# A change to a kernel

A Trainium2 kernel in raw Bass. Each change is traced through the code before it is run; then its result is given, and at the end why.

## The inputs

From the reference program:

~~~python
D_MODEL = 1024
BATCH = 1
SEQ = 1024
DEPTH = 1
CHUNK = 64
GDN_HEADS = 4
GDN_DK = 128
GDN_DV = 128
GDN_CONV = 4
SWA_Q_HEADS = 8
SWA_KV_HEADS = 2
SWA_HEAD_DIM = 64
WINDOW = 128
WIN_CHUNKS = WINDOW // CHUNK
D_MIX = GDN_HEADS * GDN_DV + SWA_Q_HEADS * SWA_HEAD_DIM
GDN_QKV = 2 * GDN_HEADS * GDN_DK + GDN_HEADS * GDN_DV
GDN_Z = GDN_HEADS * GDN_DV
SWA_Q = SWA_Q_HEADS * SWA_HEAD_DIM
SWA_KV = SWA_KV_HEADS * SWA_HEAD_DIM
D_PROJ = GDN_QKV + GDN_Z + 2 * GDN_HEADS + SWA_Q + 2 * SWA_KV
N_GROUPS = 4
EXPERTS_PER_GROUP = 4
N_EXPERTS = N_GROUPS * EXPERTS_PER_GROUP
TOP_K = 2
D_EXPERT = 256
EPS = 1e-6
kernel_name = "hybrid_gdn_swa_sink_hier_moe"
_drawn_inputs = setup_inputs
def setup_inputs(seed: int = 0) -> dict:
    key = jax.random.key(seed)
    ks = jax.random.split(key, 20)
    f32 = jnp.float32
    nrm = lambda k, shape, s: jax.random.normal(k, shape, f32) * s
    dt = jnp.exp(jax.random.uniform(ks[4], (DEPTH, GDN_HEADS), f32, np.log(1e-3), np.log(1e-1)))
    return {
        "x": jax.random.normal(ks[0], (BATCH, SEQ, D_MODEL), f32),
        "attn_norm_g": 1.0 + nrm(ks[1], (DEPTH, D_MODEL), 0.02),
        "w_in": nrm(ks[2], (DEPTH, D_MODEL, D_PROJ), D_MODEL ** -0.5),
        "conv_w": nrm(ks[3], (DEPTH, GDN_CONV, GDN_QKV), GDN_CONV ** -0.5),
        "gdn_a_log": jnp.log(jax.random.uniform(ks[5], (DEPTH, GDN_HEADS), f32, 1.0, 16.0)),
        "gdn_dt_bias": dt + jnp.log(-jnp.expm1(-dt)),
        "gdn_out_norm_g": 1.0 + nrm(ks[6], (DEPTH, GDN_DV), 0.02),
        "swa_q_norm_g": 1.0 + nrm(ks[7], (DEPTH, SWA_HEAD_DIM), 0.02),
        "swa_k_norm_g": 1.0 + nrm(ks[8], (DEPTH, SWA_HEAD_DIM), 0.02),
        "swa_sinks": nrm(ks[9], (DEPTH, SWA_Q_HEADS), 0.5),
        "w_out": nrm(ks[10], (DEPTH, D_MIX, D_MODEL), D_MIX ** -0.5),
        "ffn_norm_g": 1.0 + nrm(ks[11], (DEPTH, D_MODEL), 0.02),
        "w_group": nrm(ks[12], (DEPTH, D_MODEL, N_GROUPS), D_MODEL ** -0.5),
        "b_group": nrm(ks[13], (DEPTH, N_GROUPS), 0.01),
        "w_expert": nrm(ks[14], (DEPTH, D_MODEL, N_EXPERTS), D_MODEL ** -0.5),
        "b_expert": nrm(ks[15], (DEPTH, N_EXPERTS), 0.01),
        "w_gate_up": nrm(ks[16], (DEPTH, N_EXPERTS, D_MODEL, 2 * D_EXPERT), D_MODEL ** -0.5),
        "w_down": nrm(ks[17], (DEPTH, N_EXPERTS, D_EXPERT, D_MODEL), D_EXPERT ** -0.5),
    }
def setup_inputs(seed=0):
    import zlib
    import numpy as np
    out = dict(_drawn_inputs(seed))
    spreads = {}
    factors = {'attn_norm_g': 2.721,
     'gdn_out_norm_g': 13.13,
     'swa_q_norm_g': 8.0,
     'swa_k_norm_g': 8.0,
     'swa_sinks': 8.0,
     'b_group': 64.0,
     'b_expert': 64.0,
     'ffn_norm_g': 8.0}
    for name, (base, spread) in spreads.items():
        noise = np.random.default_rng([zlib.crc32(name.encode()), seed]).standard_normal(out[name].shape)
        drawn = base * np.exp(spread * noise) if base else spread * noise
        out[name] = __import__('jax').numpy.asarray(drawn.astype(out[name].dtype))
    for name, factor in factors.items():
        out[name] = (out[name] * factor).astype(out[name].dtype)
    return out
~~~

## The kernel

This version passes the check below. Parts that the changes do not touch are left out, as marked.

~~~python
from collections import namedtuple
from contextlib import ExitStack
import numpy as np
import concourse.bass as bass
from concourse import mybir
F32 = mybir.dt.float32
I32 = mybir.dt.int32
ALU = mybir.AluOpType
ACT = mybir.ActivationFunctionType
AX_X = mybir.AxisListType.X
P = 128
EPS = 1e-6
# ... lines 13 to 15 left out
KD = D // P
# ... lines 17 to 33 left out
GROUPS, EPG, NE, DE = 4, 4, 16, 256
# ... lines 35 to 39 left out
RING = 4
# ... lines 41 to 53 left out
def build(nc, x, x_turned, attn_norm_g, w_in, conv_w, a_log, dt_bias, out_norm_g, q_norm_g, k_norm_g, sinks,
          w_out, ffn_norm_g, b_group, b_expert, w_router, w_gate_up, w_down, out, dbg=None):
    with ExitStack() as ctx:
        def sb(name, shape, dt=F32):
            return ctx.enter_context(nc.sbuf_tensor(name, [P] + shape, dt))
# ... lines 59 to 107 left out
        V, S = V_S[:, 0:H, :], V_S[:, H:2 * H, :]
# ... lines 109 to 116 left out
        def part(*shape, early=False):
# ... lines 118 to 127 left out
        ring = [(part(KD, 2 * DE), part(DE // P, D)) for _ in range(RING - 1)]
        left, more = part(D), part(D)
        og, es, e1, e2, scratch = [part(NT, GROUPS, early=True) for _ in range(5)]
        gmax, m1, m2 = [part(NT, early=True) for _ in range(3)]
        ex = part(NT, GROUPS + 1, early=True)
        both_picks = part(NT, GROUPS, EPG, early=True)
        picks_of, prod_of = [part(TOPK, NT, NE, early=True) for _ in range(2)]
        pick1, pick2 = [picks_of[:, c].rearrange("p t (g e) -> p t g e", g=GROUPS) for c in range(TOPK)]
        prod = prod_of[:, 0].rearrange("p t (g e) -> p t g e", g=GROUPS)
        cum = part(NT, NE, early=True)
        prefer, prefer_i = part(GROUPS, early=True), part(GROUPS, early=True).bitcast(I32)
        rank = part(AHEAD, NE)
        rank_of, expert_of, mod_of, comb_of, gate_of, by_row, gate_by_row = [part(TOPK, NT) for _ in range(7)]
        past_ranks = part(TOPK, NT, RANKS)
        iota_e, steps_f = part(NE), part(RANKS)
        iota_i = part(P).bitcast(I32)
        iota_f, row_f = part(P), part(TOPK, NT)
        upper_strict = part(P)
        over = part(NE, RANKS - 2)
        spill_of, spill_to = part(NE), part(NE)
        past = part(SPILL, NE)
        texp_f, base_f, comb_f = part(SPILL), part(SPILL), part(SPILL)
        texp = part(SPILL).bitcast(I32)
        full_f, powers, half_f = part(NE + 1), part(NE + 1), part(NE)
        full, third = part(1).bitcast(I32), part(1).bitcast(I32)
        gate_h, in_row, same = part(2 * NE), part(1), part(2, P)
        table = part(2, P)
        row_d, gate_d = part(SPILL), part(SPILL)
        none, to_f = part(2 * NE), part(2 * NE)
        slot_rows, half_slots, spill_slots = [part(n).bitcast(I32) for n in (NE, 2 * NE, SPILL)]
# ... lines 158 to 193 left out
        pm = [ctx.enter_context(nc.psum_tensor(f"pm{i}", [P, 512], F32)) for i in range(8)]
        def heads(bank, n=P):
# ... lines 196 to 202 left out
        F = sems("ssx_ready rstd_ready rstd_spread hT_ready chunk_done chunk_copied halo_ready conv_step"
                 " tap_ready conv_done tanh_ready qkvT_ready swa_squared swa_gained qkn_ready u_ready"
# ... lines 205 to 210 left out
                 " xm_ready ss2_ready hm_ready hm_turned hT2_ready quarters_done quarters_ready logits_done lg_ready back_step late_step")
        R = sems("iotas route_step exp_in exp_out picks counts hots gate_hots rows_summed gates_summed rows_ready halves_ready"
                 " table_ready ready texp_ready spill_ready", "route_")
        A = sems("exp_in exp_out picks ranked rank_ready hots", "ahead_")
        M = sems("turned hT_ready gu_done tanh_ready glu_step glu_ready glu_turned glu_copied down_done y_ready", "slots_")
        gathered = [ctx.enter_context(nc.semaphore(f"gathered{b}")) for b in range(IN)]
        half_gathered = [ctx.enter_context(nc.semaphore(f"half_gathered{b}")) for b in range(HIN)]
        y_moved = [ctx.enter_context(nc.semaphore(f"y_moved{b}")) for b in range(OUT)]
        half_moved = [ctx.enter_context(nc.semaphore(f"half_moved{b}")) for b in range(HOUT)]
        w1_loaded, w2_loaded = [[ctx.enter_context(nc.semaphore(f"{n}{b}")) for b in range(RING)]
                                for n in "w1_loaded w2_loaded".split()]
        def uses(p, n):
# ... lines 223 to 241 stand in the diff
        def run_tiles(start, front, body, late, eng):
            start(0)
            front(0)
            body(0, 1, None, 2)
            for i in range(1, NT - 2):
                body(i, i + 1, i - 1, i + 2)
            body(NT - 2, NT - 1, NT - 3, None)
            body(NT - 1, None, NT - 2, None)
            late(NT - 1)
        @block.sync
        def _(sp):
            sp.dma_start(xt[:, :], x[0, 0:P, :]).then_inc(L.x_loaded, 16)
            sp.dma_start(xT[:, :, :], x_turned[0]).then_inc(L.xT_loaded, 16)
            def load_w(c):
                c0, n = CHUNKS[c]
                k = 0
                if c < 2:
                    k = KD // 2
                    sp.dma_start(w_sb[:, 0:k, c0:c0 + n],
                                 w_in[0, 0:k * P, c0:c0 + n].rearrange("(k p) n -> p k n", p=P)).then_inc(half_w_loaded[c], 16)
                sp.dma_start(w_sb[:, k:, c0:c0 + n],
                             w_in[0, k * P:, c0:c0 + n].rearrange("(k p) n -> p k n", p=P)).then_inc(w_loaded[c], 16)
            load_w(0)
            def load_rest(t):
                load_w(1)
                load_w(2)
                load_x(1)
                for c in range(3, NC_):
                    load_w(c)
                sp.dma_start(wo_sb[:, :, :], w_out[0].rearrange("(k p) n -> p k n", p=P)).then_inc(wo_loaded, 16)
            def load_x(t):
                if later(t):
                    sp.wait_ge(F.ssx_ready, t)
                    sp.dma_start(xt[:, :], x[0, bass.ts(t, P), :]).then_inc(L.x_loaded, 16)
                    sp.wait_ge(F.hT_ready, 2 * t)
# ... lines 277 to 283 stand in the diff
                if i >= RING:
                    sp.wait_ge(M.down_done, product(i - RING, FIRST))
                sp.dma_start(ring[i % RING][1],
                             w_down[0, ORDER[i]].rearrange("(k p) n -> p k n", p=P)).then_inc(w2_loaded[i % RING], 16)
            def store(t):
                sp.wait_ge(B.xm_ready, 2 * t + 2)
                sp.dma_start(out[0, bass.ts(t, P), :], xr).then_inc(L.mid_stored, 16)
                sp.wait_ge(B.hm_ready, t + 1)
                rows_ = h_last if t == NT - 2 else y_mix[:, :]
                sp.dma_start(h_mid[bass.ts(t, P), :], rows_).then_inc(L.mid_stored, 16)
            def body(t, nx, pv, nn):
                if nn is not None:
                    load_x(nn)
                if nx is None:
                    sp.wait_ge(F.chunk_done, 6 * NT)
                    for i in range(RING - 1):
# ... lines 300 to 303 left out
                sp.wait_ge(B.p_turned, t + 1)
                if nx is None:
                    sp.wait_ge(L.mid_stored, 32 * t)
                    sp.wait_ge(B.hm_turned, 2 * t)
                sp.dma_start(xr, x[0, bass.ts(t, P), :]).then_inc(L.xr_loaded, 16)
            run_tiles(lambda t: None, load_rest, body, store, sp)
            sp.wait_ge(B.out_done, 2 * NT)
            load_gate_up(RING - 1)
            load_down(RING - 1)
            for i in range(RING, NE):
                load_gate_up(i)
                load_down(i)
            sp.wait_ge(R.ready, 1)
            spilled = sp.value_load(full[0:1, 0:1], min_val=0, max_val=2 ** (NE + 1) - 1)
            sp.wait_ge(L.mid_stored, 32 * NT)
            for i in range(NE - OUT, NE):
                sp.wait_ge(y_moved[i % OUT], 32 * uses(i, OUT))
            for u in range(2 * NE - HOUT, 2 * NE):
                sp.wait_ge(half_moved[u % HOUT], 32 * uses(u, HOUT))
            with sp.If(spilled > 2 ** NE - 1):
# ... lines 324 to 330 stand in the diff
                    sp.dma_start(ring[0][1], w_down[0, bass.ds(e, 1)].rearrange("o (k p) n -> p (o k) n", p=P)
                                 ).then_inc(w2_loaded[0], 16)
                for i in range(NE + SPILL - OUT, NE + SPILL):
                    sp.wait_ge(y_moved[i % OUT], 32 * uses(i, OUT))
        @block.tensor
        def _(pe):
            def mm(o_, l_, r_, start=True, stop=True):
                return pe.matmul(o_, lhsT=l_, rhs=r_, start=start, stop=stop, skip_group_check=True)
            def turn(o_, in_):
                return pe.transpose(o_, in_, ident[:, :])
            def keep_busy(bank, n):
# ... lines 342 to 348 left out
            def project(t, c, ks=range(KD)):
                c0, n = CHUNKS[c]
                if ks[0] == 0:
                    if c < 2:
                        pe.wait_ge(F.hT_ready, 2 * t + 1 + c)
# ... lines 354 to 359 left out
                if c < 2 and t == 0:
                    for k0 in (0, KD // 2):
                        if k0:
                            pe.wait_ge(w_loaded[c], 16)
                            pe.wait_ge(F.hT_ready, 2)
# ... lines 365 to 368 left out
                elif c < 3:
                    for h in range(H):
                        for k in ks:
                            if c == h == 0 and k == KD // 2:
                                pe.wait_ge(F.hT_ready, 2 * t + 2)
# ... lines 374 to 395 left out
            def out_half(t, n, ks=range(KD), first=0, last=KD - 1):
                for k in ks:
                    ins = mm(late_banks(t)[n][:, :], yT[:, k, :], wo_sb[:, k, n * 512:(n + 1) * 512], k == first, k == last)
                if ks[-1] == last:
# ... lines 400 to 406 left out
            def logits(t):
                for k in range(KD):
                    if k % 4 == 0:
                        pe.wait_ge(B.hT2_ready, 2 * t + 1 + k // 4)
                    q = k % 4 * QUARTER
                    ins = mm(late_banks(t)[0][q:q + QUARTER, 0:P], w_rt[:, k, :], hT2[:, k, :], k < 4, k > 3)
                ins.then_inc(B.quarters_done, 1)
            def sum_logits(t):
                pe.wait_ge(B.quarters_ready, t + 1)
                mm(late_banks(t)[0][:, P:P + NL], lg_sums[:, :], pick_sums[:, :]).then_inc(B.logits_done, 1)
# ... lines 417 to 472 left out
            def late(t):
# ... lines 474 to 478 left out
                logits(t)
                sum_logits(t)
                rows_ahead()
            def body(t, nx, pv, nn):
# ... lines 483 to 486 left out
                def ahead(c, ks=range(KD)):
                    if nx is not None:
                        project(nx, c, ks)
                ahead(1)
                if nx is None:
                    window_rows(pv)
                elif pv is not None:
# ... lines 494 to 518 left out
                elif pv is not None:
                    out_half(pv, 1)
                ahead(2)
# ... lines 522 to 535 left out
                for l in range(n):
                    if l:
                        pe.wait_ge(B.x_updated, 5 * t + l)
                    else:
                        pe.wait_ge(B.aT_ready, t + 1)
                    if l < n - 1:
                        pe.wait_ge(B.aTm_ready, 5 * t + l + 1)
                        for h in range(H):
                            for c in HALVES:
                                ins = mm(pm[3][c, h * CH:(h + 1) * CH], aTm[c, l % 2, h, 0:CH], Xd[c, h, :])
                    else:
                        for h in range(H):
                            ins = mm(pm[3][HI, h * CH:(h + 1) * CH], a10T[:, h, :], Xd[LO, h, :])
                    ins.then_inc(B.y_done, 1)
# ... lines 550 to 568 stand in the diff
                            pe.wait_ge(B.lg_ready, t if nx is not None else t - 1)
                        for g in range(GRP):
                            turn(pm[6][:, g * P:(g + 1) * P],
                                 qkn[:, KVH * g:KVH * g + KVH, :].rearrange("p h d -> p (h d)"))
                        turn(pm[7][:, 0:P], qkn[:, QH:QH + KVH, :].rearrange("p h d -> p (h d)")).then_inc(B.swa_turned, 1)
                        pe.wait_ge(B.r_ready, t + 1)
                        for h in range(H):
                            ins = turn(pm[4][:, h * P:(h + 1) * P], qkvT[:, h, :])
# ... lines 577 to 583 stand in the diff
                        pe.wait_ge(B.p_ready, t + 1)
                        for h in range(QH):
                            ins = turn(pm[6 + h // 4][:, (h % 4) * P:(h % 4 + 1) * P], scores(t)[:, h, :])
                        ins.then_inc(B.p_turned, 1)
                        ahead(5, range(0, 4))
                    pe.wait_ge(B.y_copied, 6 * t + l + 1)
                    if l:
                        pe.wait_ge(B.xT_updated, 6 * t + l)
                    if l < n - 1:
                        for h in range(H):
                            for c in HALVES:
                                if l < n - 2 or c == LO:
                                    ins = mm(pm[2][c, h * CH:(h + 1) * CH], XTd[c, h, :], Yd[c, h, :])
                    else:
                        for h in range(H):
                            ins = mm(pm[2][:, h * P:(h + 1) * P], qkvT[:, h, :], S[:, h, :])
                    ins.then_inc(B.z_done, 1)
                    if l == n - 2:
                        pe.wait_ge(B.qkT_ready, t + 1)
                    if l >= n - 2:
                        for h in range(H):
                            if l < n - 1:
                                for c in HALVES:
                                    ins = mm(pm[5][c, h * CH:(h + 1) * CH], Yd[c, h, :], XTd[c, h, :])
# ... lines 608 to 613 stand in the diff
                        for g in range(GRP):
                            for kv, half in ((0, 0), (1, 1), (0, 1), (1, 0)):
                                keys = kWin[kv * DH:(kv + 1) * DH, 0:3:1 + half, :]
                                if half == 0:
                                    keys = kWin[kv * DH:(kv + 1) * DH, 0:2, :]
                                ins = mm(pm[6 + kv][half * CH:(half + 1) * CH, g * P:(g + 1) * P],
                                         qT[kv * DH:(kv + 1) * DH, g, half * CH:(half + 1) * CH], keys)
                        ins.then_inc(B.scores_done, 1)
                pe.wait_ge(B.pT_ready, t + 1)
                pe.wait_ge(B.vWin_ready, t + 1)
                for h in range(QH):
# ... lines 625 to 629 left out
                if nx is None:
                    sum_logits(pv)
# ... lines 632 to 638 left out
                ahead(5, range(4, KD))
# ... lines 640 to 666 left out
            def add_gates(first, last):
                for i, u in enumerate((EARLY_HOTS + LATE_HOTS)[first:last]):
# ... lines 669 to 712 left out
            def weights(i):
                return (0, NE // RING + i - NE) if i >= NE else (i % RING, i // RING)
            def turn_rows(i):
                pe.wait_ge(gathered[i % IN], 16 * uses(i, IN))
                if i == NE:
                    pe.wait_ge(M.y_ready, added(i - 1, RIGHT))
                if i:
                    pe.wait_ge(M.hT_ready, rows_copied(i, 0) - 2)
                for k in range(KD):
                    ins = turn(pm[k // 4][:, (k % 4) * P:(k % 4 + 1) * P], hg[i % IN][:, k * P:(k + 1) * P])
                ins.then_inc(M.turned, 1)
            def turn_halves(i):
                def products(c):
                    u = 2 * i + c
                    pe.wait_ge(half_gathered[u % HIN], 16 * uses(u, HIN))
                    for k in range(4):
                        ins = turn(pm[c][:, k * P:(k + 1) * P], hg_half[u % HIN][:, k * P:(k + 1) * P])
                    return ins
                if_filled_both(i, pm[0:2], lambda c: None, products, M.turned)
            def gate_up(i):
                w, n = weights(i)
                bank = pm[2 + i % 2]
# ... lines 735 to 747 stand in the diff
            def gate_up_halves(i):
                w, n = weights(i)
# ... lines 750 to 756 stand in the diff
                        for d, half in enumerate(HALVES):
                            both = ring[w][0][:, k, :].rearrange("p (a n) -> p a n", a=2)[:, :, d * P:(d + 1) * P]
                            ins = mm(pm[6 + c][half, 0:2 * P], rows_, both, k == 0, k == KD - 1)
# ... lines 760 to 773 stand in the diff
                for k in range(DE // P):
                    ins = mm(down_bank(i, n)[:, :], gluT[i % 2][:, k, :], ring[w][1][:, k, n * 512:(n + 1) * 512], k == 0, k == 1)
                ins.then_inc(M.down_done, 1)
            def down_half(i, c):
# ... lines 778 to 784 stand in the diff
                    pe.wait_ge(R.table_ready, 1)
                def products():
                    for k in range(DE // P):
                        for n, half in enumerate(HALVES):
                            ins = mm(bank[half, :], gluT_half[c][:, k, :], ring[w][1][:, k, n * 512:(n + 1) * 512], k == 0, k == 1)
                    return ins
                if_filled(i, c, bank, products, M.down_done)
# ... lines 792 to 827 stand in the diff
                    gate_up(i)
                    turn_glu(i)
                    down(i, 0)
                    down(i, 1)
        @block.scalar
        def _(act):
            def square_x(t):
                act.wait_ge(L.x_loaded, 16 * t + 16)
                act.activation(pT[:, :, :], xt[:, :].rearrange("p (k n) -> p k n", n=P), ACT.Square,
                               accum_out=fs[:, 0:1]).then_inc(F.ssx_ready, 1)
            def copy_chunk(t, c):
# ... lines 839 to 877 left out
            def silu(t):
                act.wait_ge(F.conv_done, t + 1)
                act.activation(ctmp[:, :, :], cv[:, :, :], ACT.Tanh).then_inc(F.tanh_ready, 1)
# ... lines 881 to 926 left out
            def body(t, nx, pv, nn):
                def ahead(c):
                    if nx is not None:
                        copy_chunk(nx, c)
                ahead(0)
                ahead(1)
# ... lines 933 to 945 left out
                ahead(2)
                for l in range(len(LEVELS)):
# ... lines 948 to 965 left out
                    if l == 3:
                        ahead(3)
# ... lines 968 to 970 left out
                    if l == 4:
# ... lines 972 to 976 left out
                        ahead(4)
# ... lines 978 to 982 left out
                ahead(5)
# ... lines 984 to 1013 left out
                square_x(t)
                load_consts()
            def gate_hot(u):
                act.activation(hot_gate[u], hot_row[u], ACT.Copy,
                               scale=gate_by_row[:, u // NT, u % NT:u % NT + 1]).then_inc(R.gate_hots, 1)
            run_tiles(start, front, body, late, act)
            act.wait_ge(A.hots, TOPK * AHEAD + 1)
            for u in EARLY_HOTS:
                gate_hot(u)
            act.wait_ge(R.exp_in, 1)
            act.activation(ex[:, AHEAD:NT, :], ex[:, AHEAD:NT, :], ACT.Exp).then_inc(R.exp_out, 1)
            act.wait_ge(R.hots, len(LATE_HOTS) + 1)
# ... lines 1026 to 1065 stand in the diff
                    copy_glu(i)
        @block.vector
        def _(v):
            def stepper(sem, t, per, more=0):
                count = [0]
                def step(ins):
                    count[0] += 1
                    ins.then_inc(sem, 1)
                    v.wait_ge(sem, per * t + more + count[0])
                return step, count
            def rsqrt(step, y, a, tmp, src, scale, plus=None):
# ... lines 1077 to 1180 left out
            class Front:
# ... lines 1182 to 1197 left out
                def copy_hT(self):
# ... lines 1199 to 1202 left out
                    for b in range(2):
                        v.tensor_tensor(hT[:, 4 * b:4 * b + 4, :], xT[:, 4 * b:4 * b + 4, :],
                                        pm[2][:, 0:P].unsqueeze(1).broadcast_to([P, 4, P]), ALU.mult).then_inc(F.hT_ready, 1)
# ... lines 1206 to 1244 left out
                def silu(self):
                    v.wait_ge(F.tanh_ready, self.t + 1)
# ... lines 1247 to 1325 left out
            def body(t, nx_, pv_, nn_):
# ... lines 1327 to 1391 left out
                for l in range(len(LEVELS)):
# ... lines 1393 to 1418 left out
                    elif l == len(LEVELS) - 1:
                        v.tensor_scalar(XT[LO, :, CH:P], heads(pm[5], CH)[LO], -1.0, None, ALU.mult).then_inc(B.xT_updated, 1)
                    if t == NT - 2:
# ... lines 1422 to 1425 left out
                        elif l == 3:
                            route_first(0, AHEAD)
                        elif l == 4:
                            route_second(0, AHEAD, A.exp_in)
                        elif l == 5:
                            picks_ahead()
                    if not nx:
# ... lines 1433 to 1435 left out
                        elif l == 3:
                            scores_less_top()
                            pv.add_x(1)
                        elif l == 4:
# ... lines 1440 to 1525 left out
            run_tiles(start, front, body, late, v)
            v.wait_ge(B.lg_ready, NT)
            step = route_step
            def rows_of(row, n, to):
                step(v.tensor_scalar(none[:, 0:n], row, 0.0, 4096.0, ALU.is_equal, ALU.mult))
                step(v.scalar_tensor_tensor(to_f[:, 0:n], row, -1.0, none[:, 0:n], ALU.add, ALU.add))
                return v.tensor_copy(to[:, 0:n], to_f[:, 0:n])
            def half_rows_of(row, n, to):
                step(v.tensor_scalar(none[:, 0:n], row, 0.0, 8192.0, ALU.is_equal, ALU.mult))
                step(v.scalar_tensor_tensor(to_f[:, 0:n], row, 2.0, none[:, 0:n], ALU.mult, ALU.add))
                step(v.tensor_scalar(to_f[:, 0:n], to_f[:, 0:n], in_row, None, ALU.add))
                return v.tensor_copy(to[:, 0:n], to_f[:, 0:n])
# ... lines 1538 to 1544 stand in the diff
            route_groups(AHEAD, NT - AHEAD)
            route_first(AHEAD, NT - AHEAD)
            route_second(AHEAD, NT - AHEAD, R.exp_in)
            route_picks(AHEAD, NT - AHEAD).then_inc(R.picks, 1)
            v.wait_ge(R.picks, 1)
            route_experts(AHEAD, NT - AHEAD)
            v.wait_ge(R.counts, 1)
            route_rows(AHEAD, NT - AHEAD, pm[1][:, 0:(NT - AHEAD) * NE].rearrange("p (t e) -> p t e", e=NE))
            for c in range(TOPK):
                for t in range(AHEAD, NT):
                    row_hots(c, t).then_inc(R.hots, 1)
            v.wait_ge(R.rows_summed, 1)
# ... lines 1557 to 1574 left out
            copy_rows(0)
# ... lines 1576 to 1588 left out
                step(v.scalar_tensor_tensor(comb_f, comb_f, float(NE), texp_f, ALU.mult, ALU.add))
                step(v.tensor_scalar(texp_f, texp_f, NE - 0.5, 1000.0, ALU.is_gt, ALU.mult))
                tt(comb_f, comb_f, texp_f, ALU.add)
                for j in range(0, SPILL, 4):
                    n = min(4, SPILL - j)
                    tt(sel_eq[:, 0:n, :], iota_f.unsqueeze(1).broadcast_to([P, n, P]), over_last(comb_f[:, j:j + n], P),
                       ALU.is_equal)
                    for src, dst in ((0, row_d), (1, gate_d)):
                        tt(sel_in[:, 0:n, :], sel_eq[:, 0:n, :], table[:, src:src + 1, :].broadcast_to([P, n, P]), ALU.mult)
                        step(v.tensor_reduce(dst[:, j:j + n], sel_in[:, 0:n, :], AX_X, ALU.add))
                rows_of(row_d, SPILL, spill_slots).then_inc(R.spill_ready, 1)
            by_half = gain2.rearrange("p (d k) -> p k d", d=2).unsqueeze(3).broadcast_to([P, 4, 2, CH])
# ... lines 1601 to 1625 stand in the diff
                gate = table[:, 1, ORDER[i]:ORDER[i] + 1] if i < NE else gate_d[:, i - NE:i - NE + 1]
                v.wait_ge(y_moved[i % OUT], 32 * uses(i, OUT) - 16)
                v.wait_ge(M.down_done, product(i, n))
                v.scalar_tensor_tensor(y, down_bank(i, n)[:, :], gate, y, ALU.mult, ALU.add).then_inc(M.y_ready, 1)
            def add_half(i, c):
                u, e = 2 * i + c, NE * c + ORDER[i]
                v.wait_ge(half_moved[u % HOUT], 32 * uses(u, HOUT) - 16)
                v.wait_ge(M.down_done, product(i, FIRST + c))
                bank = (pm[5], pm[2 + i % 2])[c]
# ... lines 1635 to 1670 stand in the diff
                    copy_rows(i)
                    swiglu(i)
                    add_out(i, 0)
                    add_out(i, 1)
        @block.gpsimd
        def _(g):
            made = ctx.enter_context(nc.semaphore("pool_made"))
            count = [0]
            def step(ins):
                count[0] += 1
                ins.then_inc(made, 1)
# ... lines 1682 to 1736 left out
            def body(t, nx, pv, nn):
# ... lines 1738 to 1749 left out
                if t == NT - 2:
                    g.wait_ge(F.hT_ready, 2 * NT)
# ... lines 1752 to 1783 left out
            def gather(i):
                if i >= IN:
                    g.wait_ge(gathered[i % IN], 16 * uses(i - IN, IN))
                    g.wait_ge(M.turned, nth(i - IN))
                g.indirect_dma_start(hg[i % IN], None, h_mid, slots(i),
                                     bounds_check=T - 1, oob_is_err=False).then_inc(gathered[i % IN], 16)
            def gather_half(i, c):
                u = 2 * i + c
                if u >= HIN:
                    g.wait_ge(half_gathered[u % HIN], 16 * uses(u - HIN, HIN))
                    g.wait_ge(M.turned, nth(i - HIN // 2, c + 1))
# ... lines 1795 to 1813 left out
            def scatter(i):
                g.wait_ge(M.y_ready, added(i, RIGHT))
                g.indirect_dma_start(out[0], slots(i), yo[i % OUT], None,
                                     bounds_check=T - 1, oob_is_err=False).then_inc(y_moved[i % OUT], 16)
            def scatter_half(i, c):
                u = 2 * i + c
                g.wait_ge(M.y_ready, added(i, FIRST + c))
# ... lines 1821 to 1828 left out
                gather_half(i, 0)
                gather_half(i, 1)
            spilled = g.value_load(full[0:1, 0:1], min_val=0, max_val=2 ** (NE + 1) - 1)
            g.wait_ge(R.gates_summed, 1)
            for i in range(NE + 1):
                if i < NE:
                    gather_base(i)
                    for c in range(2):
                        gather_base_half(i, c)
                if i + IN < NE:
                    gather(i + IN)
# ... lines 1840 to 1849 stand in the diff
                    g.wait_ge(half_moved[u % HOUT], 32 * uses(u, HOUT))
                for i in range(NE - OUT, NE):
                    g.wait_ge(y_moved[i % OUT], 32 * uses(i, OUT))
                for i in range(NE, NE + SPILL):
                    gather(i)
                    gather_base(i)
                    scatter(i)
_INS = ["x", "x_turned", "attn_norm_g", "w_in", "conv_w", "gdn_a_log", "gdn_dt_bias", "gdn_out_norm_g", "swa_q_norm_g",
        "swa_k_norm_g", "swa_sinks", "w_out", "ffn_norm_g", "b_group", "b_expert", "w_router",
        "w_gate_up", "w_down"]
def laid_out(inputs):
# ... lines 1861 to 1880 left out
~~~

## The check

Each version is built for the chip and then run in the instruction-level simulator with its race detector on. The run must end, and the outputs must be finite and agree with the reference within bounds. A version can fail by a data race, a semaphore race, a deadlock, NaN or inf, wrong values, a read of memory that it has not written, or a refusal by the build. The simulator fills memory that was never written with NaN and refuses most reads of bytes that still belong to an earlier tile.

## Change 1, to the kernel above

~~~diff
--- before.py
+++ after.py
@@ -223,19 +223,18 @@
             return p // n + 1
         def nth(i, c=0):
             return 3 * i + c + 1 if i < NE else 2 * NE + i + 1
+        def gated(i, c=0):
+            return 3 * i + (3, 1, 2)[c] if i == NE - 1 else nth(i, c)
         def rows_copied(i, c=0):
             return 4 * i + c + 2 if i < NE else 2 * NE + 2 * i + 2
         def product(i, part):
-            if i == NE - 1:
-                return 4 * i + part + 1
-            return 4 * i + (1, 3, 4, 2)[part] if i < NE else 2 * NE + 2 * i + part + 1
-        def added(i, part):
-            if i == NE - 1:
-                return 4 * i + part + 1
-            return 4 * i + (1, 3, 4, 2)[part] if i < NE else 2 * NE + 2 * i + part + 1
+            if i >= NE - 2:
+                return 4 * i + ((1, 4, 3, 2), (3, 4, 1, 2))[i - NE + 2][part] if i < NE else 2 * NE + 2 * i + part + 1
+            return 4 * i + (1, 3, 4, 2)[part]
+        added = product
         LEFT, RIGHT, FIRST, SECOND = range(4)
         def down_bank(i, n):
-            return pm[0] if i == NE - 1 and n else pm[4]
+            return pm[1 - n] if i == NE - 1 else pm[4]
         block = ctx.enter_context(nc.Block())
         def later(t):
             return not isinstance(t, int) or t > 0
@@ -277,7 +276,7 @@
                     sp.dma_start(xT[:, :, :], x_turned[t]).then_inc(L.xT_loaded, 16)
             def load_gate_up(i):
                 if i >= RING:
-                    sp.wait_ge(M.gu_done, nth(i - RING, 2))
+                    sp.wait_ge(M.gu_done, gated(i - RING, 2))
                 sp.dma_start(ring[i % RING][0],
                              w_gate_up[0, ORDER[i]].rearrange("(k p) n -> p k n", p=P)).then_inc(w1_loaded[i % RING], 16)
             def load_down(i):
@@ -324,7 +323,7 @@
                 sp.wait_ge(R.texp_ready, 1)
                 for j in range(SPILL):
                     e = sp.value_load(texp[0:1, j:j + 1], min_val=0, max_val=NE - 1)
-                    sp.wait_ge(M.gu_done, nth(NE + j) - 1)
+                    sp.wait_ge(M.gu_done, gated(NE + j) - 1)
                     sp.dma_start(ring[0][0], w_gate_up[0, bass.ds(e, 1)].rearrange("o (k p) n -> p (o k) n", p=P)
                                  ).then_inc(w1_loaded[0], 16)
                     sp.wait_ge(M.down_done, product(NE + j, LEFT) - 1)
@@ -550,19 +549,17 @@
                     if l == 0:
                         if nx is not None:
                             keys_by_state()
-                            if pv is not None:
-                                logits(pv)
                         else:
                             out_half(pv, 1, range(3, 4), 4, 3)
-                    if l == 1 and nx is not None and pv is not None:
-                        sum_logits(pv)
                     if nx is None:
                         if l == 4:
                             turn_xm(pv)
                         elif l == 5:
                             logits(pv)
                     if l == 1:
-                        ahead(3, range(0, 4))
+                        ahead(3, range(0, 2))
+                        if nx is not None and pv is not None:
+                            sum_logits(pv)
                     elif l == 2:
                         pe.wait_ge(F.qkn_ready, t + 1)
                         if later(t):
@@ -577,7 +574,6 @@
                         ins.then_inc(B.q_turned, 1)
                     elif l == 3:
                         ahead(3, range(4, KD))
-                        ahead(4, range(0, 2))
                     elif l == 4:
                         ahead(4, range(2, KD))
                     elif l == 5:
@@ -608,6 +604,12 @@
                             else:
                                 ins = mm(pm[5][LO, h * CH:(h + 1) * CH], Yd[HI, h, :], XT[HI, h, CH:P])
                         ins.then_inc(B.zt_done, 1)
+                    if l == 0 and nx is not None and pv is not None:
+                        logits(pv)
+                    elif l == 1:
+                        ahead(3, range(2, 4))
+                    elif l == 3:
+                        ahead(4, range(0, 2))
                     if l == 2:
                         pe.wait_ge(B.qT_ready, t + 1)
                         pe.wait_ge(B.kWin_ready, t + 1)
@@ -735,13 +737,13 @@
                 pe.wait_ge(w1_loaded[w], 16 * n + 16)
                 pe.wait_ge(M.hT_ready, rows_copied(i))
                 if i > 1:
-                    pe.wait_ge(M.glu_copied, nth(i - 2))
+                    pe.wait_ge(M.glu_copied, gated(i - 2))
                     pe.wait_ge(M.y_ready, added(min(i, NE + 1) - 2, SECOND))
                 for k in range(KD):
                     ins = mm(bank[:, :], hgT[:, k, :], ring[w][0][:, k, :], k == 0, k == KD - 1)
                 ins.then_inc(M.gu_done, 1)
             def turn_glu(i):
-                pe.wait_ge(M.glu_ready, nth(i))
+                pe.wait_ge(M.glu_ready, gated(i))
                 for k in range(DE // P):
                     ins = turn(pm[2 + i % 2][:, k * P:(k + 1) * P], glu[:, k * P:(k + 1) * P])
                 ins.then_inc(M.glu_turned, 1)
@@ -750,7 +752,7 @@
                 def free(c):
                     pe.wait_ge(M.hT_ready, rows_copied(i, c + 1))
                     if i:
-                        pe.wait_ge(M.glu_copied, nth(i - 1, c + 1))
+                        pe.wait_ge(M.glu_copied, gated(i - 1, c + 1))
                 def products(c):
                     for k in range(KD):
                         rows_ = hgT_half[c][:, k % 4, HALVES[k // 4]]
@@ -760,14 +762,14 @@
                     return ins
                 if_filled_both(i, pm[6:8], free, products, M.gu_done)
             def turn_half_glu(i):
-                pe.wait_ge(M.glu_ready, nth(i, 2))
+                pe.wait_ge(M.glu_ready, gated(i, 2))
                 if_filled_both(i, pm[6:8], lambda c: None, lambda c: turn(pm[6 + c][:, 2 * P:3 * P], glu_half[c]), M.glu_turned)
             def down(i, n):
                 w, m = weights(i)
                 if n == 0:
                     pe.wait_ge(w2_loaded[w], 16 * m + 16)
-                    pe.wait_ge(M.glu_copied, nth(i))
-                    if i:
+                    pe.wait_ge(M.glu_copied, gated(i))
+                    if i and i != NE - 1:
                         pe.wait_ge(M.y_ready, added(i - 1, RIGHT))
                 elif i != NE - 1:
                     pe.wait_ge(M.y_ready, added(i, LEFT))
@@ -778,7 +780,7 @@
                 w, m = weights(i)
                 bank = (pm[5], pm[2 + i % 2])[c]
                 pe.wait_ge(w2_loaded[w], 16 * m + 16)
-                pe.wait_ge(M.glu_copied, nth(i, c + 1))
+                pe.wait_ge(M.glu_copied, gated(i) if i == NE - 1 and c else gated(i, c + 1))
                 if i and c == 0:
                     pe.wait_ge(M.y_ready, added(i - 1, FIRST))
                 if i == 0 and c == 0:
@@ -792,36 +794,40 @@
             keep_busy(pm[3], 1)
             turn_rows(0)
             keep_busy(pm[3], 1)
-            for i in range(NE + 1):
-                if i < NE:
-                    gate_up(i)
-                    if i:
-                        turn_glu(i - 1)
-                        turn_half_glu(i - 1)
-                    turn_halves(i)
-                else:
+            for i in range(NE - 1):
+                gate_up(i)
+                if i:
+                    turn_glu(i - 1)
                     turn_half_glu(i - 1)
+                turn_halves(i)
                 if i == 0:
                     sum_gates()
-                if i == NE:
-                    down(i - 1, 0)
-                    down(i - 1, 1)
-                    down_half(i - 1, 0)
-                    down_half(i - 1, 1)
-                    continue
-                if i:
+                else:
                     down(i - 1, 0)
                     down_half(i - 1, 1)
                 gate_up_halves(i)
-                if i == NE - 1:
-                    turn_glu(i)
                 if i == 0:
                     sum_half_gates()
-                if i + 1 < NE:
-                    turn_rows(i + 1)
+                turn_rows(i + 1)
                 if i:
                     down(i - 1, 1)
                     down_half(i - 1, 0)
+            last = NE - 1
+            turn_halves(last)
+            turn_glu(last - 1)
+            turn_half_glu(last - 1)
+            down(last - 1, 0)
+            gate_up_halves(last)
+            gate_up(last)
+            down_half(last - 1, 1)
+            down_half(last - 1, 0)
+            turn_half_glu(last)
+            down(last - 1, 1)
+            turn_glu(last)
+            down_half(last, 0)
+            down_half(last, 1)
+            down(last, 0)
+            down(last, 1)
             with pe.If(spilled > 2 ** NE - 1):
                 for i in range(NE, NE + SPILL):
                     turn_rows(i)
@@ -1026,40 +1032,42 @@
             for u in LATE_HOTS:
                 gate_hot(u)
             def gate_tanh(i):
-                act.wait_ge(M.gu_done, nth(i))
+                act.wait_ge(M.gu_done, gated(i))
                 if i:
-                    act.wait_ge(M.glu_ready, nth(i - 1))
+                    act.wait_ge(M.glu_ready, gated(i - 1))
                 act.activation(tnh, pm[2 + i % 2][:, 0:DE], ACT.Tanh, scale=0.5).then_inc(M.tanh_ready, 1)
             def copy_glu(i):
-                act.wait_ge(M.glu_turned, nth(i))
+                act.wait_ge(M.glu_turned, gated(i))
                 if i > 1:
                     act.wait_ge(M.down_done, product(i - 2, RIGHT))
                 act.activation(gluT[i % 2].rearrange("p k n -> p (k n)"), pm[2 + i % 2][:, 0:DE],
                                ACT.Copy).then_inc(M.glu_copied, 1)
             def copy_half_glu(i, c):
-                act.wait_ge(M.glu_turned, nth(i, c + 1))
+                act.wait_ge(M.glu_turned, gated(i, c + 1))
                 if i:
                     act.wait_ge(M.down_done, product(i - 1, FIRST + c))
                 act.activation(gluT_half[c].rearrange("p k n -> p (k n)"), pm[6 + c][:, 2 * P:3 * P],
                                ACT.Copy).then_inc(M.glu_copied, 1)
             def half_tanh(i, c):
-                act.wait_ge(M.gu_done, nth(i, c + 1))
+                act.wait_ge(M.gu_done, gated(i, c + 1))
                 if i:
-                    act.wait_ge(M.glu_ready, nth(i - 1, c + 1))
+                    act.wait_ge(M.glu_ready, gated(i - 1, c + 1))
                 act.activation(tnh_half[c], pm[6 + c][:, 0:P], ACT.Tanh, scale=0.5).then_inc(M.tanh_ready, 1)
             act.wait_ge(R.ready, 1)
             spilled = act.value_load(full[0:1, 0:1], min_val=0, max_val=2 ** (NE + 1) - 1)
             for i in range(NE):
-                gate_tanh(i)
+                if i < NE - 1:
+                    gate_tanh(i)
                 if i:
                     copy_glu(i - 1)
                     for c in range(2):
                         copy_half_glu(i - 1, c)
                 for c in range(2):
                     half_tanh(i, c)
-            copy_glu(NE - 1)
+            gate_tanh(NE - 1)
             for c in range(2):
                 copy_half_glu(NE - 1, c)
+            copy_glu(NE - 1)
             with act.If(spilled > 2 ** NE - 1):
                 for i in range(NE, NE + SPILL):
                     gate_tanh(i)
@@ -1538,7 +1546,7 @@
             def copy_rows(i):
                 v.wait_ge(M.turned, nth(i))
                 if i:
-                    v.wait_ge(M.gu_done, nth(i - 1))
+                    v.wait_ge(M.gu_done, gated(i - 1))
                 for n in range(2):
                     v.tensor_tensor(hgT[:, 4 * n:4 * n + 4, :], heads(pm[n]), wide(gain2[:, 4 * n:4 * n + 4]),
                                     ALU.mult).then_inc(M.hT_ready, 1)
@@ -1601,25 +1609,25 @@
             def copy_half(i, c):
                 v.wait_ge(M.turned, nth(i, c + 1))
                 if i:
-                    v.wait_ge(M.gu_done, nth(i - 1, c + 1))
+                    v.wait_ge(M.gu_done, gated(i - 1, c + 1))
                 v.tensor_tensor(hgT_half[c].rearrange("p k (d n) -> p k d n", d=2),
                                 heads(pm[c]).rearrange("p k (d n) -> p k d n", d=2), by_half,
                                 ALU.mult).then_inc(M.hT_ready, 1)
             def swiglu(i):
                 bank = pm[2 + i % 2]
-                v.wait_ge(M.tanh_ready, nth(i))
+                v.wait_ge(M.tanh_ready, gated(i))
                 if i:
-                    v.wait_ge(M.glu_turned, nth(i - 1))
+                    v.wait_ge(M.glu_turned, gated(i - 1))
                 v.scalar_tensor_tensor(tnh, tnh, 1.0, bank[:, 0:DE], ALU.add, ALU.mult).then_inc(M.glu_step, 1)
-                v.wait_ge(M.glu_step, nth(i))
+                v.wait_ge(M.glu_step, gated(i))
                 v.scalar_tensor_tensor(glu, tnh, 0.5, bank[:, DE:2 * DE], ALU.mult, ALU.mult).then_inc(M.glu_ready, 1)
             def half_swiglu(i, c):
-                v.wait_ge(M.tanh_ready, nth(i, c + 1))
+                v.wait_ge(M.tanh_ready, gated(i, c + 1))
                 if i:
-                    v.wait_ge(M.glu_turned, nth(i - 1, c + 1))
+                    v.wait_ge(M.glu_turned, gated(i - 1, c + 1))
                 t = tnh_half[c]
                 v.scalar_tensor_tensor(t, t, 1.0, pm[6 + c][:, 0:P], ALU.add, ALU.mult).then_inc(M.glu_step, 1)
-                v.wait_ge(M.glu_step, nth(i, c + 1))
+                v.wait_ge(M.glu_step, gated(i, c + 1))
                 v.scalar_tensor_tensor(glu_half[c], t, 0.5, pm[6 + c][:, P:2 * P], ALU.mult, ALU.mult).then_inc(M.glu_ready, 1)
             def add_out(i, n):
                 y = yo[i % OUT][:, n * 512:n * 512 + 512]
@@ -1635,36 +1643,38 @@
                 v.scalar_tensor_tensor(yo_half[u % HOUT], bank[:, :], gate_h[:, e:e + 1], yo_half[u % HOUT], ALU.mult,
                                        ALU.add).then_inc(M.y_ready, 1)
             spilled = v.value_load(full[0:1, 0:1], min_val=0, max_val=2 ** (NE + 1) - 1)
-            for i in range(NE + 1):
-                if i < NE:
-                    copy_half(i, 0)
-                    copy_half(i, 1)
+            for i in range(NE - 1):
+                copy_half(i, 0)
+                copy_half(i, 1)
                 if i == 0:
                     v.wait_ge(R.gates_summed, 1)
                     v.tensor_copy(table[:, 1, :], pm[5][:, 0:P]).then_inc(R.table_ready, 1)
                     v.wait_ge(R.gates_summed, 2)
                     v.tensor_copy(gate_h, pm[5][:, P:P + 2 * NE]).then_inc(R.table_ready, 1)
-                if i == NE - 1:
-                    swiglu(i)
-                if i == NE:
-                    add_out(i - 1, 0)
-                    add_out(i - 1, 1)
-                    add_half(i - 1, 0)
-                    add_half(i - 1, 1)
-                    continue
                 if i:
                     add_out(i - 1, 0)
                     add_half(i - 1, 1)
-                if i + 1 < NE:
-                    copy_rows(i + 1)
+                copy_rows(i + 1)
                 if i:
                     add_out(i - 1, 1)
                     add_half(i - 1, 0)
-                if i < NE:
-                    if i < NE - 1:
-                        swiglu(i)
-                    half_swiglu(i, 0)
-                    half_swiglu(i, 1)
+                swiglu(i)
+                half_swiglu(i, 0)
+                half_swiglu(i, 1)
+            last = NE - 1
+            copy_half(last, 0)
+            copy_half(last, 1)
+            add_out(last - 1, 0)
+            half_swiglu(last, 0)
+            half_swiglu(last, 1)
+            swiglu(last)
+            add_half(last - 1, 1)
+            add_half(last - 1, 0)
+            add_out(last - 1, 1)
+            add_half(last, 0)
+            add_half(last, 1)
+            add_out(last, 0)
+            add_out(last, 1)
             with v.If(spilled > 2 ** NE - 1):
                 spill_rows()
                 for i in range(NE, NE + SPILL):
@@ -1840,10 +1850,13 @@
                 if i + HIN // 2 < NE:
                     for c in range(2):
                         gather_half(i + HIN // 2, c)
-                if i:
+                if i and i < NE - 1:
                     scatter(i - 1)
-                    for c in (0, 1) if i == NE else (1, 0):
+                for c in (1, 0) if i < NE else (0, 1):
+                    if i:
                         scatter_half(i - 1, c)
+                if i >= NE - 1:
+                    scatter(i - 1)
             with g.If(spilled > 2 ** NE - 1):
                 g.wait_ge(R.spill_ready, 1)
                 for u in range(2 * NE - HOUT, 2 * NE):
~~~

### Trace

1. Hunks in order.
- Helpers: new `gated`; `product` gains special rows for i = 14 and 15; `added = product`; `down_bank(15, n)` becomes `pm[1 - n]`.
- SP: the waits on `M.gu_done` use `gated`.
- PE attention: `logits`, `sum_logits`, and parts of `ahead(3)` and `ahead(4)` move within levels 0, 1 and 3.
- PE expert functions: waits on `M.glu_copied` and `M.glu_ready` use `gated`. `down(15, 0)` loses its `M.y_ready` wait. `down_half(15, 1)` waits for `gated(15)`.
- PE main loop: runs to 14, then a hand-written tail for `last` = 15.
- ACT: `gate_tanh(15)` moves after the half tanhs, and `copy_glu(15)` after the half copies.
- DVE: `gated` waits, and a tail for 15.
- Pool: for i = 15 the scatter of 14 follows its halves.

2. Do the `gated` values match the new increment order? `gated(15, c)` = 45 + (3, 1, 2)[c], so the full block is 48 and the halves are 46 and 47. PE issues `gate_up_halves(last)` then `gate_up(last)`, giving gu_done 46, 47, 48. ACT issues `half_tanh(15, 0)`, `half_tanh(15, 1)`, then `gate_tanh(15)`: 46, 47, 48. DVE runs the two half swiglus, then `swiglu(last)`: the same. PE then runs `turn_half_glu(last)` and `turn_glu(last)`, and ACT the half copies and then `copy_glu(15)`. All agree. `M.turned` keeps `nth`: `turn_rows(15)` is 46 and `turn_halves(15)` gives 47 and 48.

3. `product(14, ·)` = 56 + (1, 4, 3, 2): LEFT 57, RIGHT 60, FIRST 59, SECOND 58. PE order is `down(14, 0)`, `down_half(14, 1)`, `down_half(14, 0)`, `down(14, 1)`: 57, 58, 59, 60. `product(15, ·)` = 60 + (3, 4, 1, 2), and the tail ends with half 0, half 1, down 0, down 1: 61 to 64. DVE adds in the same order, so `added = product` holds. For i = 16, LEFT is 32 + 32 + 1 = 65, which continues the count. A middle trip, i = 7, keeps (1, 3, 4, 2).

4. Banks at the tail. `down(15, 0)` writes `pm[1]` and `down(15, 1)` writes `pm[0]`. Their last readers are `copy_half(15, 1)` and `copy_half(15, 0)`, which DVE runs before it raises glu_ready to 47, the count that `turn_half_glu(15)` waits for. That makes dropping the `pm[4]` wait harmless. `down_half(15, 1)` writes `pm[3]`, read last by `copy_glu(15)`; its wait is 48, which covers that copy. `gate_up(15)` writes `pm[3]` after `added(13, SECOND)` = 54 and glu_copied 40, covering both earlier readers. `down_half(14, 1)` writes `pm[2]` after glu_copied 45, past `copy_glu(14)` at 43. No collision here.

5. Cycles in the tail? `gate_up_halves(15)` needs glu_copied 44 and 45. ACT makes them after glu_turned 44 and 45, issued earlier on PE, and after down_done 56 and 54, from trip 14. `half_swiglu(15)` precedes `add_half(14, ·)` on DVE, and needs gu_done 46 and 47, which PE issues before `down_half(14, ·)`. `copy_half_glu(15, c)` needs down_done 59 and 58, issued before `turn_half_glu(15)`. `down(14, 1)` needs y_ready 57, from DVE's earlier `add_out(14, 0)`. The chain ends without a loop. Pool waits for 58, 59, 60 at i = 15, then 61, 62, 64, in rising order.

6. The tail puts `gate_up_halves(last)` in front of `gate_up(last)`. Who waits for the weights that it reads? The read is `both = ring[w][0][:, k, :]` with `weights(15)` = (3, 3), so `ring[3][0]`. The writer is `load_gate_up(15)`: `sp.dma_start(ring[i % RING][0], ...)` with `.then_inc(w1_loaded[i % RING], 16)`. That buffer's full count is 16·3 + 16 = 64 on `w1_loaded[3]`.

7. The only PE wait for that count in the printed code is `pe.wait_ge(w1_loaded[w], 16 * n + 16)`, in `gate_up`. Could `gate_up_halves` hold one of its own? Its printed head is `w, n = weights(i)`, at line 749. The hunk at 750 goes on with `def free(c):`, so no line is missing between. `free` waits for `M.hT_ready` and `M.glu_copied`; `products` goes straight to the matmuls. `weights` only returns numbers. `if_filled_both` is left out, but its arguments are i, the banks, two functions and a semaphore, and `turn_halves` uses it with no weights, so a w1 wait there would have no visible purpose.

8. Could an earlier wait imply it? In the old loop `gate_up(15)` opened trip 15, before the halves, and its wait served both. In the new tail the PE waits before the halves concern `M.*`, `half_gathered` and `w2_loaded[2]` (for `down(14, 0)`). `gate_up(14)` waits on `w1_loaded[2]`, another slot. The last wait on `w1_loaded[3]` was for i = 11, at 48. No printed ACT, DVE or Pool line waits on `w1_loaded`, so no indirect order through them. SP issues the DMA after gu_done `gated(11, 2)` = 36, but does not wait for its end. The Trainium skill's DMA page says that the ordering an author has is the completion semaphore at its full increment, and that placement on one queue does not order DMAs. So a write into `ring[3][0]` and the matmul reads of it have no edge.

9. Does the read execute? The products sit behind a test of whether the half is filled. There are 2048 picks over 16 experts, 128 on average, so an overflow past the 128-row block is about as likely as not for any one expert, if the left-out routing spreads the picks evenly. `ORDER[15]` and the counts are not printed. If the halves of that expert are empty, the read may be skipped and the unordered pair never appears.

10. Attention hunks. `ahead(3)` now runs k 0–1, 2–3, then 4–7; `ahead(4)` runs 0–1, then 2–7: each k once and in order. `logits(pv)` follows the level-0 `z_done`, and `sum_logits(pv)` at level 1 still follows it. The engine that raises `B.quarters_ready`, and its place relative to `y_copied`, lie in left-out lines, as do the banks of chunks 3 and 4. No fault is visible.

11. Weighing: counts, banks and cycles close. The remaining finding is the lost order between the DMA on `w1_loaded[3]` and `gate_up_halves(15)`, reported by the race detector if that half is filled, even where the transfer finishes early in time. The forecast is a data race on `ring[3][0]`; the doubt is whether the guarded branch runs.

Verdict before the run: it fails with a data race (chance of passing: 22 in 100).

### Result

The version failed with a data race.

~~~text
PsumBankConflict: PSUM bank conflict (core 0): PE WRITE(pm0) and the earlier DVE READ(pm0) both use PSUM bank 0, partitions 0-31, and nothing orders them: the earlier instruction is DVE instruction #1721 and engine PE is only synchronized with DVE instructions through #1719.
Prior Instruction I-10918 : DVE TensorTensor wait:S[slots_gu_done]>=43 out=[dt.float32@ctmp_set:[[1536, 128], [1, 512]]] in=[dt.float32@pm0_set:[[512, 128], [1, 512]], dt.float32@gain2_set:[[8, 128], [1, 4], [0, 128]]] op=AluOpType.mult  update:S[slots_hT_ready]++1
Current Instruction I-6009 :  PE Matmult out=[dt.float32@pm0_set:[[512, 64], [1, 64]]] in=[dt.float32@ident_set:[[128, 64], [1, 64]], dt.float32@eye_set:[[64, 64], [1, 64]]] start_tensor_calc=True stop_tensor_calc=True is_transpose=True tile_size=(64, 64) tile_position=(0, 0)  update:S[slots_turned]+=2
~~~

## Trying a fix

The earlier instruction, DVE #1721, reads `pm0` into 512 elements after `slots_gu_done` 43 = `gated(14)`. It is the first product of `copy_rows(15)`. The PE transpose adds 2 to `slots_turned`, so it is likely the unfilled branch of `if_filled_both` in `turn_halves(15)`. In the old loop `gate_up(15)` stood before it and waited for `M.hT_ready` 62 = `rows_copied(15)`, after both row copies. The tail's `turn_halves(last)` in front of `gate_up(last)` lost that wait. A repair must supply it before `turn_halves(last)`, outside the guard, so that both branches have it and the new order stays. The same move took the `w1_loaded[3]` wait for 64 from `gate_up_halves(last)`, as steps 6 to 8 found, so that needs one as well.

~~~diff
--- before.py
+++ after.py
@@ -814,8 +814,11 @@
                     down_half(i - 1, 0)
             last = NE - 1
+            pe.wait_ge(M.hT_ready, rows_copied(last))
             turn_halves(last)
             turn_glu(last - 1)
             turn_half_glu(last - 1)
             down(last - 1, 0)
+            w, n = weights(last)
+            pe.wait_ge(w1_loaded[w], 16 * n + 16)
             gate_up_halves(last)
             gate_up(last)
~~~

Count 62 arrives after both products of `copy_rows(15)`, so either branch may then write `pm[0:2]`. DVE needs turned 46 and gu_done 43, issued by PE before the tail, plus trip 13's sums, which need nothing of the tail, so no cycle arises. The weight wait asks for 64, the full count of four loads, and SP needs nothing later from PE. The later counts and banks close on a recount; the remaining doubt lies in left-out guard, gather and attention lines. Chance of passing: 84 in 100.

The patched version passed the check.

The run confirms that the two waits together clear the report and that the counts end without a deadlock; the patched version was not run on a chip. The patch cures the fault and keeps the new tail order. The `w1_loaded[3]` wait was not tested alone, so its need rests on the code. The unfilled branch was a guess at left-out lines, marked likely.

## Why change 1 failed

The rule that decides the case is the message's: a TensorE write and a VectorE read of one PSUM bank and quadrant need an order between them, whichever branch the write comes from. Before the change `gate_up(15)` opened its trip, and its waits protected the later calls on the same queue too. For the weights the rule is that a DMA's data has landed only at the full increment of its completion semaphore.

A run on a chip could be spoiled: the Trainium skill's page "PSUM — Partial Sum Buffer" says that a TensorE write meeting a VectorE read in one bank and quadrant raises `PSUM_COLLISION` and mostly spoils the read. Not run on a chip.

The trace in hindsight. The forecast of a data race came true by a wrong cause: the trace blamed the weight load into `ring[3][0]`, while the report is about `pm0`. Step 4 is false: "No collision here." It checked `pm0` for `down(15, 1)` but not for `turn_halves(15)`, which lost the wait for 62. Step 11 is false: "counts, banks and cycles close"; bank 0 does not. Steps 6 to 8 hold on the printed lines: 64, 48 and 36 recount correctly, and the patched version adds the weight wait, but no run reported that fault. Step 9 rested on left-out lines and its doubt stays open; the reported transpose likely comes from the unfilled path.

To carry over. When a call is moved ahead of another on the same engine, list every wait the other call holds and check each buffer and PSUM bank that the moved call touches against it, not only the operand first noticed.
